# A change to a kernel

A Trainium2 kernel in raw Bass. Each change is traced through the code before it is run; then its result is given, and at the end why.

## The inputs

From the reference program:

~~~python
D_MODEL = 2048
BATCH = 1
SEQ = 512
DEPTH = 1
CHUNK = 64
N_BRANCH = 4
BRANCH_W = D_MODEL // 4
GMLP_BLOCK = 128
GMLP_GROUPS = 4
GMLP_GW = BRANCH_W // GMLP_GROUPS
HEAD_DIM = 64
N_Q_HEADS = BRANCH_W // HEAD_DIM
N_KV_HEADS = 2
Q_PER_KV = N_Q_HEADS // N_KV_HEADS
WINDOW = 128
WIN_CHUNKS = WINDOW // CHUNK
POOL_WINDOWS = (2, 4, 8, 16)
POOL_GROUPS = 4
POOL_GW = BRANCH_W // POOL_GROUPS
POOL_OUT_GW = D_MODEL // POOL_GROUPS
CONV_W = 31
D_FF = -(-8 * D_MODEL // (3 * 256)) * 256
IN_A = 2 * BRANCH_W
IN_B_Q = N_Q_HEADS * HEAD_DIM
IN_B_KV = N_KV_HEADS * HEAD_DIM
IN_B = IN_B_Q + 2 * IN_B_KV
IN_C = BRANCH_W
IN_D = 2 * BRANCH_W
D_IN = IN_A + IN_B + IN_C + IN_D
NEG = float(np.finfo(np.float32).min)
kernel_name = "hybrid_gated_parallel_mixers_chunk_causal"
_drawn_inputs = setup_inputs
def setup_inputs(seed: int = 0) -> dict:
    key = jax.random.key(seed)
    ks = jax.random.split(key, 32)
    L, D = DEPTH, D_MODEL
    def nrm(k, shape, scale):
        return jax.random.normal(k, shape, jnp.float32) * scale
    def gain(k, shape):
        return 1.0 + nrm(k, shape, 0.05)
    return {
        "x": nrm(ks[0], (BATCH, SEQ, D), 1.0),
        "norm_mix_pre": gain(ks[1], (L, D)),
        "norm_mix_post": gain(ks[2], (L, D)),
        "norm_ffn_pre": gain(ks[3], (L, D)),
        "norm_ffn_post": gain(ks[4], (L, D)),
        "w_in": nrm(ks[5], (L, D, D_IN), D ** -0.5),
        "a_vnorm_g": gain(ks[6], (L, BRANCH_W)),
        "a_vnorm_b": nrm(ks[7], (L, BRANCH_W), 0.02),
        "a_w_s": nrm(ks[8], (L, GMLP_GROUPS, GMLP_BLOCK, GMLP_BLOCK), GMLP_BLOCK ** -0.5),
        "a_b_s": gain(ks[9], (L, GMLP_GROUPS, GMLP_BLOCK)),
        "a_w_out": nrm(ks[10], (L, BRANCH_W, D), BRANCH_W ** -0.5),
        "b_sinks": nrm(ks[11], (L, N_Q_HEADS), 0.5),
        "b_w_out": nrm(ks[12], (L, BRANCH_W, D), BRANCH_W ** -0.5),
        "c_w_map": nrm(ks[13], (L, POOL_GROUPS, POOL_GW, POOL_OUT_GW), POOL_GW ** -0.5),
        "c_scale": gain(ks[14], (L, D)),
        "d_w_dw": nrm(ks[15], (L, CONV_W, BRANCH_W), CONV_W ** -0.5),
        "d_b_dw": nrm(ks[16], (L, BRANCH_W), 0.02),
        "d_ln_g": gain(ks[17], (L, BRANCH_W)),
        "d_ln_b": nrm(ks[18], (L, BRANCH_W), 0.02),
        "d_w_out": nrm(ks[19], (L, BRANCH_W, D), BRANCH_W ** -0.5),
        "w_gate": nrm(ks[20], (L, N_BRANCH, D, D), D ** -0.5),
        "b_gate": nrm(ks[21], (L, N_BRANCH, D), 0.02),
        "w_o": nrm(ks[22], (L, D, D), D ** -0.5),
        "w_ffn_in": nrm(ks[23], (L, D, 2 * D_FF), D ** -0.5),
        "w_ffn_out": nrm(ks[24], (L, D_FF, D), D_FF ** -0.5),
    }
def setup_inputs(seed=0):
    import zlib
    import numpy as np
    out = dict(_drawn_inputs(seed))
    spreads = {}
    factors = {'a_vnorm_g': 3.343,
     'a_vnorm_b': 8.0,
     'a_b_s': 3.03,
     'b_sinks': 8.0,
     'd_b_dw': 3.766,
     'd_ln_g': 2.732,
     'd_ln_b': 8.0,
     'b_gate': 8.0}
    for name, (base, spread) in spreads.items():
        noise = np.random.default_rng([zlib.crc32(name.encode()), seed]).standard_normal(out[name].shape)
        drawn = base * np.exp(spread * noise) if base else spread * noise
        out[name] = __import__('jax').numpy.asarray(drawn.astype(out[name].dtype))
    for name, factor in factors.items():
        out[name] = (out[name] * factor).astype(out[name].dtype)
    return out
~~~

## The kernel

This version passes the check below. Parts that the changes do not touch are left out, as marked.

~~~python
from contextlib import ExitStack
import numpy as np
import concourse.bass as bass
from concourse import mybir
F32 = mybir.dt.float32
F16 = mybir.dt.float16
I32 = mybir.dt.int32
ALU = mybir.AluOpType
ACT = mybir.ActivationFunctionType
AX = mybir.AxisListType
P = 128
D = 2048
S = 512
HS = S // 2
KT = D // P
KP = KT // 2
BW = 512
BT = BW // P
# ... lines 19 to 34 left out
FFN_BANK = (0, 2, 4, 0)
WSCALE = 256.0
UNSCALE = 1.0 / WSCALE
UW = KP * P
STAGES, RING = 8, 4
SU = 7
N_IN = 13
PAIRS = KT // 2
C_D, C_B, C_AV, C_AU, C_C = 0, 4, 7, 9, 11
BRANCHES = (3, 1, 0, 2)
PLAIN_O, PLAIN_FFN = 2, 4
# ... lines 46 to 53 left out
E_UNIT = [O_UNIT[c] - 1 for c in range(PAIRS - 4, PAIRS)]
# ... lines 55 to 57 left out
U_END = U_X + SU * NX
# ... lines 59 to 62 left out
E_G, E_O = N_IN, N_IN + 4
E_F = E_O + PAIRS
UNIT_AT, UNIT_W, UNIT_SUMS, FREED = [], [], [], []
# ... lines 66 to 71 left out
def strassen_units(cs, width=UW, order=range(7)):
# ... lines 73 to 110 left out
DONE = [None] * U_END
FIRST_FFN = [(E_UNIT + [U_F + i for i in range(4)])[n] for n in (0, 4, 1, 5, 2, 3, 6, 7)]
for n, u in enumerate([u for u in range(U_F) if u not in E_UNIT] + FIRST_FFN + list(range(U_F + 4, U_END))):
    DONE[u] = n + 1
RING_UNITS = [u for u in range(U_END) if u not in E_UNIT]
WSLOT, WPREV = {u: n % RING for n, u in enumerate(RING_UNITS)}, dict(zip(RING_UNITS[RING:], RING_UNITS))
V_PRE, V_POST, V_FPRE, V_FPOST, V_CS = 0, KT, 2 * KT, 3 * KT, 4 * KT
V_BG = 5 * KT
V_DW = V_BG + 4 * KT
V_DB = V_DW + CONV_W * BT
V_LG = V_DB + BT
V_LB = V_LG + BT
NV = V_LB + BT
# ... lines 124 to 129 stand in the diff
    def up(self):
        self.n += 1
        return self.n
    def now(self):
        return self.n
def at(base, per_turn=0, turn=None):
    return base if turn is None else turn * per_turn + base
def block_program(nc, x, w_in, w_gate, w_branch, w_c, w_o, w_ffn_in, w_ffn_out, vecs_d, rows_d, ws_d,
                  out, x2_spill, t_spill, y_spill):
    with ExitStack() as ctx:
        def sb(name, shape, dt):
            return ctx.enter_context(nc.sbuf_tensor(name, shape, dt))
        def sem(name):
            return ctx.enter_context(nc.semaphore(name))
        K2 = KT * S
        b2 = BT * S
        stage = sb("stage", [P, STAGES, UW], F32)
        wq = sb("wq", [P, RING, 2, UW], F16)
        region_t = sb("region_t", [P, K2], F32)
        region_f = sb("region_f", [P, K2 + K2 + K2 // 2 + K2], F32)
        work = sb("work", [P, 2304], F32)
        vecs = sb("vecs", [P, NV], F32)
# ... lines 152 to 157 left out
        rinv_sb = sb("rinv_sb", [P, S], F32)
        std = sb("std", [P, S], F32)
# ... lines 160 to 166 left out
        def view(region, start, n, dt, pattern=None, **sizes):
            v = region[:, start:start + n]
            if dt != F32:
                v = v.bitcast(dt)
            return v.rearrange(pattern, **sizes) if pattern else v
        H, O, E, X = 0, K2, 2 * K2, 2 * K2 + K2 // 2
# ... lines 173 to 179 left out
        a_v = view(region_f, O, b2, F32, "p (k s) -> p k s", k=BT)
        key = view(region_f, O + 2 * b2, S, F16, "p (l s) -> p l s", l=2)
        val = view(region_f, O + 2 * b2 + S, S, F32)
# ... lines 183 to 188 left out
        E_UP = E + NR + BT * P + 2 * P
        sig1_0 = view(region_f, E_UP, S, F32)
# ... lines 191 to 193 left out
        x_in = view(region_f, X, K2, F32, "p (k s) -> p k s", k=KT)
        conv = view(region_f, X, b2, F32, "p (k s) -> p k s", k=BT)
        c_x = conv
        prob_t = view(region_f, X + b2, b2, F16, "p (u l m q) -> p u l m q", u=2, l=2, m=2)
        sig0_0 = view(region_f, X + b2 + HS, S, F32)
        t_h = view(region_f, O + 2 * b2, 4 * S, F32, "p (u q s) -> p u q s", u=2, q=4)
        a_vn = view(region_f, X + 2 * b2, b2, F32, "p (m c) -> p m c", m=NB)
        a_u = view(region_f, X + 3 * b2, b2, F32, "p (k s) -> p k s", k=BT)
        merged = view(region_f, X, K2, F16, SET, **set_sizes)
        h2 = merged
        f = view(region_f, 0, FP * 3 * HS, F16, "p (i q l s) -> p i q l s", i=FP, q=3, l=2)
        FREE = FP * 3 * HS
        f_pair = [view(region_f, FREE + j * 5 * HS, 5 * HS, F32, "p (q s) -> p q s", q=5) for j in range(2)]
# ... lines 207 to 213 stand in the diff
        tset = view(region_t, 0, K2, F16, "p (q i l s) -> p q i l s", q=4, i=KP, l=2)
        ffn = view(region_f, 0, K2, F32, "p (k s) -> p k s", k=KT)
        x2b = view(region_t, 0, K2, F32, "p (h k s) -> p h k s", h=2, k=KT)
        squares = view(work, 0, 4 * S, F32, "p (u s) -> p u s", u=4)
        copies = view(work, 0, 3 * HS, F32, "p (u s) -> p u s", u=3)
        cb = view(work, 3 * HS, 2 * S, F32, "p (t s) -> p t s", t=2)
        o_square = view(work, 3 * HS + 2 * S, S, F32)
# ... lines 221 to 232 left out
        psum = ctx.enter_context(nc.psum_tensor("psum", [P, 8, S], F32))
        rinv = psum[:, 6, :]
# ... lines 235 to 237 left out
        vecs_landed, rows_landed, ws_landed = sem("vecs_landed"), sem("rows_landed"), sem("ws_landed")
# ... lines 239 to 243 left out
        t_back = [[sem(f"t_back{p}_{q}") for q in range(4)] for p in range(3)]
        consts_ready, ident_zero, ident_ready, posi_ready = (
            sem("consts_ready"), sem("ident_zero"), sem("ident_ready"), sem("posi_ready"))
        cs_ready, wst_masked = sem("cs_ready"), sem("wst_masked")
        hi_ready, lo_ready, sums_made, unit_done = sem("hi_ready"), sem("lo_ready"), sem("sums_made"), sem("unit_done")
        copied, c_read, sig_ready, sig_used = sem("copied"), sem("c_read"), sem("sig_ready"), sem("sig_used")
        t_made, t_hi, t_lo, v_made = sem("t_made"), sem("t_hi"), sem("t_lo"), sem("v_made")
        evicted0, evicted1 = sem("evicted0"), sem("evicted1")
# ... lines 252 to 258 stand in the diff
            sem(n) for n in ("conv_done", "mean_done", "centered", "csq_ready", "var_done",
                             "cstd_ready", "cnorm_ready", "silu_ready", "d_hi", "d_lo"))
        vt_done, vt_ready, s_done, s_used, s_shift, exp_ready, prob_ready, pt_done, pt_ready = (
            sem(n) for n in ("vt_done", "vt_ready", "s_done", "s_used", "s_shift", "exp_ready",
                             "prob_ready", "pt_done", "pt_ready"))
        pv_done, b_hi, b_lo = sem("pv_done"), sem("b_hi"), sem("b_lo")
        qk_lo, vt_lo, pt_lo = sem("qk_lo"), sem("vt_lo"), sem("pt_lo")
# ... lines 266 to 270 left out
        y_used, merged_ready, m_hi, m_lo = (
            sem(n) for n in ("y_used", "merged_ready", "m_hi", "m_lo"))
# ... lines 273 to 286 left out
        def tile_set(s, k):
            return s[:, :, k % 2, k // 2, :, :]
        block = ctx.enter_context(nc.Block())
        @block.sync
        def _(sp):
            def load(q, src, width=UW):
                if PREV[q] is not None:
                    sp.wait_ge(lo_ready, FREED[PREV[q]])
                sp.dma_start(stage[:, SLOT[q], 0:width], src).then_inc(landed[SLOT[q]], 16)
# ... lines 296 to 302 stand in the diff
            for q in range(8, 4 * N_IN):
                load(q, w_in[q])
            q = 4 * N_IN
            for jj in range(PAIRS):
                for j, b in enumerate(BRANCHES):
                    for i in range(4):
                        load(q + i, w_gate[jj, j, i])
# ... lines 310 to 427 left out
        def _(pool):
# ... lines 429 to 443 left out
            pool.wait_ge(ident_ready, 1)
            pool.wait_ge(posi_ready, 1)
# ... lines 446 to 452 stand in the diff
            for g in range(BT):
                if g >= 2:
                    pool.wait_ge(win_used, g - 1)
                src = c_x[:, g, :]
                for k in range(g + 1):
                    d = 1 << k
                    dst = squares[:, 2 * (g % 2) + (g - k) % 2, :]
                    nc.gpsimd.tensor_copy(dst[:, 0:d], src[:, 0:d]).then_inc(pool_step, 1)
                    step.up()
                    last = nc.gpsimd.tensor_tensor(dst[:, d:S], src[:, d:S], src[:, 0:S - d], ALU.add)
                    last.then_inc(pool_step, 1)
                    pool.wait_ge(pool_step, step.up())
                    src = dst
# ... lines 466 to 494 left out
            for i, first, n, half in POOL_ADDS:
                pool.wait_ge(y_scaled, i + 1)
                some = x2_part(first, n, half)
                nc.gpsimd.tensor_tensor(some, some, part(ffn, first, n, half), ALU.add).then_inc(y_pool, 1)
        @block.scalar
        def _(act):
            def hi(u):
                q = UNIT_AT[u]
                if UNIT_SUMS[u]:
                    act.wait_ge(sums_made, UNIT_SUMS[u])
                else:
                    act.wait_ge(landed[SLOT[q]], LANDS[q])
                if u in E_UNIT:
                    dst = wq_e[:, E_UNIT.index(u), 0, 0:UNIT_W[u]]
                elif 4 <= u < 8:
                    dst = wq_t[:, u - 4, 0, 0:UNIT_W[u]]
                else:
                    dst = wq[:, WSLOT[u], 0, 0:UNIT_W[u]]
                    if u >= RING:
                        act.wait_ge(unit_done, DONE[WPREV[u]])
                nc.scalar.activation(dst, stage[:, SLOT[q], 0:UNIT_W[u]], ACT.Copy, scale=WSCALE).then_inc(hi_ready, 1)
            def hi_chunk(n):
                for q in range(4 * n, 4 * n + 4):
                    act.wait_ge(landed[q % STAGES], 16 * (q // STAGES + 1))
# ... lines 519 to 530 stand in the diff
            def norm_root(i, src, done, value, eps=RMS_EPS):
                act.wait_ge(done, value)
                nc.scalar.activation(rms[:, i, :], src, ACT.Sqrt, scale=1.0 / D, bias=eps).then_inc(rms_ready, 1)
            def load_sqrt_table():
# ... lines 535 to 553 stand in the diff
                nc.scalar.activation(prob[:, u % 2, :, lo_key:], prob[:, u % 2, :, lo_key:], ACT.Exp).then_inc(exp_ready, 1)
                nc.scalar.activation(smax[:, 1, :], smax[:, 1, :], ACT.Exp).then_inc(exp_ready, 1)
            def evict_prob_t(u):
# ... lines 557 to 560 left out
                nc.scalar.activation(prob_t[:, u % 2, 0, m0:, :], psum[:, 4 + m0:6, :], ACT.Copy).then_inc(pt_ready, 1)
# ... lines 562 to 567 left out
            def tasks(k):
# ... lines 569 to 583 left out
                if k in (18, 19):
                    act.wait_ge(cnorm_ready, 1)
                    for i in range(2 * (k - 18), 2 * (k - 18) + 2):
                        nc.scalar.activation(conv[:, i, :], conv[:, i, :], ACT.Silu,
                                             scale=vecs[:, V_LG + i:V_LG + i + 1],
                                             bias=vecs[:, V_LB + i:V_LB + i + 1]).then_inc(silu_ready, 1)
                if k == 19:
                    act.wait_ge(silu_ready, BT)
                    nc.scalar.activation(d_out[:, :, 0, :], conv[:, :, :], ACT.Copy).then_inc(d_hi, 1)
                if k == 25:
                    act.wait_ge(lnvar_ready, NB)
                    nc.scalar.activation(lnrs[:, :], lnmv[:, :, 1], ACT.Sqrt, bias=LN_EPS).then_inc(lnstd_ready, 1)
                if k == 29:
                    act.wait_ge(au_ready, BT)
                    nc.scalar.activation(a_out[:, :, 0, :], a_u[:, :, :], ACT.Copy).then_inc(a_hi, 1)
                if k == 32:
# ... lines 600 to 634 stand in the diff
                act.wait_ge(t_made, i + 1)
                nc.scalar.activation(tset[:, :, i, 0, :], t_h[:, i % 2], ACT.Copy).then_inc(t_hi, 1)
            def first_gate(j):
# ... lines 638 to 659 stand in the diff
            def merged_high(jj):
                act.wait_ge(merged_ready, jj + 1)
                for t in range(2):
                    nc.scalar.activation(merged[:, :, t, jj, 0, :], acc[:, t, :].rearrange("p (h s) -> p h s", h=2),
                                         ACT.Copy).then_inc(m_hi, 1)
            def keep_product(u, cs, i):
                act.wait_ge(unit_done, DONE[u])
# ... lines 667 to 669 left out
            def gate(jj, j):
                b, u, cs = BRANCHES[j], U_G + GU * (jj - 1) + (SU + 1) * j, CS_G + 4 * (jj - 1) + j
                col = V_BG + b * KT + 2 * jj
# ... lines 673 to 679 left out
                hi(u + 7)
# ... lines 681 to 691 stand in the diff
                    gate(jj, j)
            def t_high_merged(i):
                act.wait_ge(t_made, KP + i + 1)
                nc.scalar.activation(tset[:, :, i, 0, :], t_m[i % 3], ACT.Copy).then_inc(t_hi, 1)
            act.wait_ge(unit_done, DONE[U_O - 4])
# ... lines 697 to 699 left out
            def norm_tile(u, dst, gain, j, sums):
# ... lines 701 to 705 left out
                nc.scalar.activation(dst[:, j, :], psum[:, t, :], ACT.Copy,
                                     scale=vecs[:, gain + j:gain + j + 1]).then_inc(evicted1 if t else evicted0, 1)
# ... lines 708 to 919 left out
        def _(dve):
            step, adds = Count(), Count()
            V = nc.vector
            def lo(u):
                q, w = UNIT_AT[u], UNIT_W[u]
                if u in E_UNIT:
                    slot = wq_e[:, E_UNIT.index(u)]
                elif 4 <= u < 8:
                    slot = wq_t[:, u - 4]
                else:
                    slot = wq[:, WSLOT[u]]
                dve.wait_ge(hi_ready, u + 1)
                V.scalar_tensor_tensor(out=slot[:, 1, 0:w], in0=stage[:, SLOT[q], 0:w], scalar=WSCALE,
                                       in1=slot[:, 0, 0:w], op0=ALU.mult, op1=ALU.subtract).then_inc(lo_ready, 1)
            def lo_chunk(n):
                slots = wq_t if n % 2 else wq
                dve.wait_ge(hi_ready, 4 * n + 4)
                V.scalar_tensor_tensor(out=slots[:, :, 1, :], in0=stage[:, 4 * (n % 2):4 * (n % 2) + 4, :], scalar=WSCALE,
                                       in1=slots[:, :, 0, :], op0=ALU.mult, op1=ALU.subtract).then_inc(lo_ready, 4)
# ... lines 939 to 992 left out
            dve.wait_ge(dve_step, step.now())
            V.reciprocal(poolfix[:, :, :], poolfix[:, :, :]).then_inc(dve_step, 1)
            dve.wait_ge(dve_step, step.up())
            for g, w in enumerate(POOL_WINDOWS):
                ins = V.tensor_scalar(poolfix[:, g, :], poolfix[:, g, :], float(w), None, ALU.mult)
# ... lines 998 to 1034 stand in the diff
                keys = 2 * P - k0
                pu = prob[:, u % 2, :, k0:]
# ... lines 1037 to 1040 left out
                bank = psum[:, 2:4, :].rearrange("p b (k j) -> p (b k) j", k=2)[:, :, k0:]
# ... lines 1042 to 1059 left out
                V.tensor_tensor(smax[:, 2, :], smax[:, 2, :], smax[:, 1, :], ALU.add).then_inc(dve_step, 1)
# ... lines 1061 to 1063 left out
                V.reciprocal(smax[:, 3, :], smax[:, 2, :]).then_inc(dve_step, 1)
                dve.wait_ge(dve_step, step.up())
# ... lines 1066 to 1076 stand in the diff
                                ALU.subtract).then_inc(vt_lo, 1)
            def probs_low(u):
                m0 = 0 if u >= 2 else 1
                dve.wait_ge(pt_ready, u + 1)
                V.tensor_tensor(prob_t[:, u % 2, 1, m0:, :], psum[:, 4 + m0:6, :], prob_t[:, u % 2, 0, m0:, :],
                                ALU.subtract).then_inc(pt_lo, 1)
# ... lines 1083 to 1113 left out
            def tasks(k):
# ... lines 1115 to 1166 left out
                if k == 30:
                    dve.wait_ge(a_hi, 1)
                    V.tensor_tensor(a_out[:, :, 1, :], a_u[:, :, :], a_out[:, :, 0, :], ALU.subtract).then_inc(a_lo, 1)
                if k in (27, 31):
                    for g, w in list(enumerate(POOL_WINDOWS))[0 if k == 27 else 2:2 if k == 27 else 4]:
                        dve.wait_ge(win_ready, g + 1)
                        V.scalar_tensor_tensor(out=c_x[:, g, :], in0=squares[:, 2 * (g % 2), :], scalar=1.0 / w,
                                               in1=c_x[:, g, :], op0=ALU.mult, op1=ALU.subtract).then_inc(win_used, 1)
# ... lines 1175 to 1194 stand in the diff
                i = 2 * (4 * jj + j)
                dve.wait_ge(unit_done, DONE[y_unit])
                if j == 0 and jj >= 1:
                    dve.wait_ge(m_lo, 2 * jj)
                for t in range(2):
                    c = V_CS + 2 * jj + t
                    scale = vecs[:, c:c + 1] if BRANCHES[j] == 2 else UNSCALE
# ... lines 1202 to 1234 left out
            for j in range(4):
                B, k = U_G0 + 5 * j, 2 * (N_IN + j)
                tasks(k)
                lo(B + 4)
# ... lines 1239 to 1241 left out
                    make_s3(U_G, 0)
                lo(B + 5)
# ... lines 1244 to 1249 stand in the diff
                    h_sums(3 * j + 2)
                if j < 3:
                    h_t_low(3 * j + 1)
                else:
                    make_s2(U_G, 0)
                    make_s1(U_G, 0)
# ... lines 1256 to 1264 stand in the diff
                dve.wait_ge(m_lo, 2 * i + 2)
                if i >= 3:
                    dve.wait_ge(t_lo, KP + i - 2)
                V.tensor_tensor(t.rearrange("p (h r) s -> p h r s", h=2), merged[:, :, :, i, 0, :], merged[:, :, :, i, 1, :],
                                ALU.add).then_inc(dve_step, 1)
                dve.wait_ge(dve_step, step.up())
# ... lines 1271 to 1276 stand in the diff
                lo(u + 4)
                lo(u + 5)
# ... lines 1279 to 1282 left out
                if following:
                    make_s3(*following)
# ... lines 1285 to 1295 stand in the diff
                if j == 1 and 3 <= jj < 6:
                    m_sums(jj - 3)
                lo(u + 11)
                dve.wait_ge(sig_ready, 2 * cs + 2)
                merge(jj, j, u + SU, (cb[:, 0, :], cb[:, 1, :]))
# ... lines 1301 to 1435 left out
            def x_low(i):
                t_low(i, t_ffn[:, i % 2], 2 * KP + i + 1)
# ... lines 1438 to 1631 left out
        def _(pe):
            mm = nc.tensor.matmul
            def three(bank, w, w_at, x_hi, x_lo, start, stop):
                to = psum[:, bank, :]
                if len(x_hi.shape) == 3:
                    to = to.rearrange("p (h s) -> p h s", h=2)
                mm(to, w[:, 0, w_at:w_at + P], x_hi, start=start, stop=False)
                mm(to, w[:, 0, w_at:w_at + P], x_lo, start=False, stop=False)
                return mm(to, w[:, 1, w_at:w_at + P], x_hi, start=False, stop=stop)
# ... lines 1641 to 1662 left out
            def keep_clock(n):
                for _ in range(n):
                    mm(psum[:, 4, 0:P], ones[:, :], ident[:, :], start=True, stop=True)
# ... lines 1666 to 1679 left out
            def gather_others(half):
                some = slice(2 * half, 2 * half + 2)
# ... lines 1682 to 1692 left out
            def spread_half(half):
                pe.wait_ge(irms_ready, 5 - half)
                for m in (2 * half, 2 * half + 1):
                    last = mm(psum[:, RINV_BANK[half], m * P:m * P + P], irms[:, 3, m:m + 1].to_broadcast([P, P]), ident[:, :],
# ... lines 1697 to 1706 stand in the diff
                                  skip_group_check=True)
                last.then_inc(sum_ready, 1)
            def spread(i, bank=6):
                pe.wait_ge(irms_ready, i + 1)
                for m in range(NB):
                    last = mm(psum[:, bank, m * P:m * P + P], irms[:, i, m:m + 1].to_broadcast([P, P]), ident[:, :],
                              start=True, stop=True)
                last.then_inc(rinv_ready, 1)
            def first_chunk():
                for k in range(KT):
                    if k % 4 == 0:
                        pe.wait_ge(lo_ready, k // 4 + 1)
                    pe.wait_ge(h_lo, k + 1)
                    xk = tile_set(h, k)
                    for t in range(2):
# ... lines 1722 to 1727 stand in the diff
                for k, c in ([(k, c) for k in range(FFN_TURNS) for c in range(2)] +
                             [(k, c) for c in range(2) for k in range(FFN_TURNS, KT)]):
                    if c == 0:
                        pe.wait_ge(h_lo, KT + k + 1)
                    if k % 4 == 0:
                        pe.wait_ge(lo_ready, (U_F + k // 4 if c else E_UNIT[k // 4]) + 1)
                    xk = tile_set(h2, k)
# ... lines 1735 to 1746 left out
            def scores(u):
# ... lines 1748 to 1752 left out
                for p in range(4):
                    to = psum[:, 2 + p // 2, (p % 2) * 2 * P + k0:(p % 2) * 2 * P + 2 * P]
# ... lines 1755 to 1786 left out
            def tasks(k):
# ... lines 1788 to 1807 left out
                    heads(k - 18)
# ... lines 1809 to 1815 stand in the diff
                    for i in range(BT):
                        last = nc.tensor.transpose(psum[:, 7, i * P:i * P + P], a_v[:, i, m * P:m * P + P], ident[:, :])
# ... lines 1818 to 1826 left out
            def branch(u, j, g):
                b = BRANCHES[j]
                src, kts = ((a_out, BT), (b_out, BT), (c_out, 1), (d_out, BT))[b]
# ... lines 1830 to 1838 left out
            def strassen(s, u, cs, first=False, units=0, chunks=0, turn=None):
# ... lines 1840 to 1854 left out
                pe.wait_ge(lo_ready, at(u + 5, units, turn))
                pe.wait_ge(copied, at(3 * cs + 2, 3 * chunks, turn))
                product(u + 4, Q1, lambda i: tset[:, 0, i], False)
                pe.wait_ge(lo_ready, at(u + 6, units, turn))
                product(u + 5, Q4, lambda i: s[:, 1, 1, i], True)
                pe.wait_ge(lo_ready, at(u + 7, units, turn))
                pe.wait_ge(c_read, at(3 * cs + 1, 3 * chunks, turn))
# ... lines 1862 to 1884 stand in the diff
                u, n = U_G0 + 5 * j, N_IN + j
                pe.wait_ge(evicted0, E_G + j)
                plain_tile(u, 0, h, wq)
                tasks(2 * n + 1)
                pe.wait_ge(evicted1, E_G + j)
# ... lines 1890 to 2049 left out
    w_in = np.concatenate([_by_k(proj[:, order[:2 * P]]), _halves(proj[:, order[2 * P:]])]).reshape(-1, P, UW)
# ... lines 2051 to 2069 left out
    vecs = np.concatenate([by_tile(a[n][0]) for n in (
        "norm_mix_pre", "norm_mix_post", "norm_ffn_pre", "norm_ffn_post", "c_scale", "b_gate",
        "d_w_dw", "d_b_dw", "d_ln_g", "d_ln_b")], axis=1)
# ... lines 2073 to 2089 left out
~~~

## The check

Each version is built for the chip and then run in the instruction-level simulator with its race detector on. The run must end, and the outputs must be finite and agree with the reference within bounds. A version can fail by a data race, a semaphore race, a deadlock, NaN or inf, wrong values, a read of memory that it has not written, or a refusal by the build. The simulator fills memory that was never written with NaN and refuses most reads of bytes that still belong to an earlier tile. The race detector takes semaphore waits and drains, with what follows from them, as order. Queue order serves between TensorE's matmuls and transposes, except in the row-tile case below; on another engine it does not order a compute instruction's write after an earlier compute instruction's read, whatever the distance. It also counts as data races, when nothing orders them, two engines on one PSUM bank and 32-partition quadrant, reads included; two matmuls from different row tiles of one tiling mode into one bank and quadrant; and two Pool instructions in which different Q7 cores both read or both write the same 16 partitions, the cores being counted from each operand's start partition. A wait on an engine's compute instruction covers its earlier compute instructions. Most reads of SBUF or PSUM bytes last written under another tensor's name are refused, padding included.

## Change 1, to the kernel above

~~~diff
--- before.py
+++ after.py
@@ -124,6 +124,7 @@
 R_VG, R_VB, R_BS, R_SK = 0, BW, 2 * BW, 3 * BW
 NR = 3 * BW + 8
 HALF0, HALF1 = slice(0, 64), slice(64, 128)
+SQ_SLOT = (0, 1, 2, 3, 1, 2, 3, 1)
 class Count:
     def __init__(self):
         self.n = 0
@@ -207,7 +208,7 @@
         f_sums = view(region_f, FREE + 10 * HS, 4 * HS, F16, "p (q l s) -> p q l s", q=4, l=2)
         f_sums_words = view(region_f, FREE + 10 * HS, 4 * HS, F32, "p (q s) -> p q s", q=4)
         spare = stage[:, 1:4, :].rearrange("p u n -> p (u n)")
-        x_squares = view(region_t, 0, K2, F32, "p (k s) -> p k s", k=KT)
+        x_squares = view(region_t, 0, 2 * b2, F32, "p (u k s) -> p u k s", u=4, k=2)
         query = view(region_t, 0, b2, F16, "p (k l s) -> p k l s", k=BT, l=2)
         prob = view(region_t, b2, b2, F32, "p (u k j) -> p u k j", u=2, k=4)
         wq_t = view(region_t, 2 * b2, 2 * b2, F16, "p (u l n) -> p u l n", u=4, l=2)
@@ -252,7 +253,8 @@
         x_squared, sq_ready, sq_used = sem("x_squared"), sem("sq_ready"), sem("sq_used")
         sum_ready, rms_ready, rinv_ready = sem("sum_ready"), sem("rms_ready"), sem("rinv_ready")
         irms_ready, rinv_copied = sem("irms_ready"), sem("rinv_copied")
-        xr_ready, h_hi, h_lo = sem("xr_ready"), sem("h_hi"), sem("h_lo")
+        h_hi, h_lo, rinv_scaled = sem("h_hi"), sem("h_lo"), sem("rinv_scaled")
+        gate_open, qk_hi, gelu_ready, gate_scaled = sem("gate_open"), sem("qk_hi"), sem("gelu_ready"), sem("gate_scaled")
         mix_scaled = sem("mix_scaled")
         glu_ready = sem("glu_ready")
         conv_done, mean_done, centered, csq_ready, var_done, cstd_ready, cnorm_ready, silu_ready, d_hi, d_lo = (
@@ -296,7 +298,9 @@
             sp.dma_start(vecs[:, :], vecs_d).then_inc(vecs_landed, 16)
             for i in range(PAIRS):
                 sp.dma_start(x_in[:, 2 * i:2 * i + 2, :], x[:, 2 * i:2 * i + 2, :]).then_inc(x_landed[i], 16)
-            for q in range(8):
+                if i % 2 == 0:
+                    load(i // 2, w_in[i // 2])
+            for q in range(4, 8):
                 load(q, w_in[q])
             sp.dma_start(rows, rows_d.partition_broadcast(P)).then_inc(rows_landed, 16)
             sp.dma_start(wst, ws_d).then_inc(ws_landed, 16)
@@ -446,7 +450,7 @@
             nc.gpsimd.memset(wst[HALF1, :, 0:CHUNK], 0.0).then_inc(wst_masked, 1)
             pool.wait_ge(wst_masked, 1)
             for i in range(BT):
-                pool.wait_ge(evicted1, i + 1)
+                pool.wait_ge(gate_open, i + 1)
                 nc.gpsimd.tensor_tensor(glu[:, i, :], squares[:, 2 * (i % 2), :], squares[:, 2 * (i % 2) + 1, :],
                                         ALU.mult).then_inc(glu_ready, 1)
             pool.wait_ge(evicted1, C_C + 2)
@@ -519,12 +523,6 @@
                 act.wait_ge(unit_done, DONE[4 * (n - 2) + 3])
                 dst = (wq_t if n % 2 else wq)[:, :, 0, :]
                 nc.scalar.activation(dst, stage[:, 4 * (n % 2):4 * (n % 2) + 4, :], ACT.Copy, scale=WSCALE).then_inc(hi_ready, 4)
-            def evict0(u, dst, func=ACT.Identity, **kw):
-                act.wait_ge(unit_done, DONE[u])
-                nc.scalar.activation(dst, psum[:, 0, :], func, scale=UNSCALE, **kw).then_inc(evicted0, 1)
-            def evict1(u, dst, func=ACT.Identity, **kw):
-                act.wait_ge(unit_done, DONE[u])
-                nc.scalar.activation(dst, psum[:, 1, :], func, scale=UNSCALE, **kw).then_inc(evicted1, 1)
             def mean_root(src, n, eps, done, value, ready):
                 act.wait_ge(done, value)
                 nc.scalar.activation(std[:, :], src, ACT.Sqrt, scale=1.0 / n, bias=eps).then_inc(ready, 1)
@@ -535,19 +533,39 @@
                 nc.scalar.activation(warm[:, :], ones[:, 0:1], ACT.Sqrt).then_inc(act_step, 1)
             act.wait_ge(consts_ready, 1)
             load_sqrt_table()
-            for b in range(PAIRS):
+            act.wait_ge(vecs_landed, 16)
+            def x_high(b):
                 act.wait_ge(x_landed[b], 16)
-                for k, n in ((2 * b, 2),) if b < PAIRS - 1 else ((KT - 2, 1), (KT - 1, 1)):
-                    nc.scalar.activation(x_squares[:, k:k + n, :], x_in[:, k:k + n, :], ACT.Square).then_inc(x_squared, 1)
-            for u in range(3):
+                for k in (2 * b, 2 * b + 1):
+                    nc.scalar.activation(tile_set(h, k)[:, :, 0, :], x_in[:, k, :].rearrange("p (h s) -> p h s", h=2),
+                                         ACT.Copy, scale=vecs[:, V_PRE + k:V_PRE + k + 1]).then_inc(h_hi, 1)
+            def x_square(b):
+                if b >= 4:
+                    act.wait_ge(sq_used, b - 3)
+                nc.scalar.activation(x_squares[:, SQ_SLOT[b], :, :], x_in[:, 2 * b:2 * b + 2, :], ACT.Square).then_inc(x_squared, 1)
+            x_high(0)
+            hi(0)
+            x_high(1)
+            x_square(0)
+            x_high(2)
+            hi(1)
+            x_square(1)
+            x_high(3)
+            x_square(2)
+            x_high(4)
+            hi(2)
+            x_high(5)
+            x_square(3)
+            x_high(6)
+            hi(3)
+            x_high(7)
+            x_square(4)
+            hi(4)
+            for b in range(5, PAIRS):
+                x_square(b)
+            for u in range(5, 8):
                 hi(u)
             norm_root(0, psum[:, 7, 0:NB], sum_ready, 1)
-            for k in range(KT):
-                if k == 12:
-                    hi(3)
-                act.wait_ge(xr_ready, k + 1 if k < 2 else 2 * (k // 2) + 2)
-                nc.scalar.activation(tile_set(h, k)[:, :, 0, :], squares[:, k % 4, :].rearrange("p (h s) -> p h s", h=2),
-                                     ACT.Copy, scale=vecs[:, V_PRE + k:V_PRE + k + 1]).then_inc(h_hi, 1)
             def exp_part(u):
                 act.wait_ge(s_shift, u + 1)
                 lo_key = 0 if u >= 2 else P
@@ -600,35 +618,34 @@
                     act.wait_ge(win_used, BT)
                     act.wait_ge(t_lo, KP)
                     nc.scalar.activation(c_out[:, :, 0, :], c_x[:, :, :], ACT.Copy).then_inc(c_hi, 1)
-            def evictions(n):
+            def finish(n, t):
+                if C_B + 2 < n < C_C or n < C_B + 3 and (n >= C_B or t):
+                    act.wait_ge(evicted1 if t else evicted0, n + 1)
                 if n < C_B:
-                    if n >= 2:
-                        act.wait_ge(glu_ready, n - 1)
-                    return [(squares[:, 2 * (n % 2), :], ACT.Identity), (squares[:, 2 * (n % 2) + 1, :], ACT.Sigmoid)]
-                if n < C_B + 2:
-                    return [(query[:, 2 * (n - C_B) + t, 0, :], ACT.Identity) for t in range(2)]
-                if n == C_B + 2:
-                    return [(key[:, 0, :], ACT.Identity), (val, ACT.Identity)]
-                if n < C_C:
+                    if t:
+                        gate_in = squares[:, 2 * (n % 2) + 1, :]
+                        nc.scalar.activation(gate_in, gate_in, ACT.Sigmoid).then_inc(gate_open, 1)
+                elif n < C_B + 3:
+                    i = 2 * (n - C_B) + t
+                    if i <= BT:
+                        dst = query[:, i, 0, :] if i < BT else key[:, 0, :]
+                        nc.scalar.activation(dst, squares[:, i % BT, :], ACT.Copy).then_inc(qk_hi, 1)
+                elif n < C_C:
                     dst, i = (a_v, n - C_AV) if n < C_AU else (a_u, n - C_AU)
-                    return [(dst[:, 2 * i + t, :], ACT.Gelu) for t in range(2)]
-                if n == C_C:
-                    act.wait_ge(d_lo, 1)
-                return [(c_x[:, 2 * (n - C_C) + t, :], ACT.Identity) for t in range(2)]
-            for n in range(N_IN):
-                if n == 0:
-                    for u in range(4, 8):
-                        hi(u)
-                elif n + 1 < N_IN:
+                    tile = dst[:, 2 * i + t, :]
+                    nc.scalar.activation(tile, tile, ACT.Gelu).then_inc(gelu_ready, 1)
+            hi_chunk(2)
+            finish(0, 1)
+            for n in range(1, N_IN):
+                if 2 <= n < N_IN - 1:
                     hi_chunk(n + 1)
                 tasks(2 * n)
-                to = evictions(n)
-                evict0(4 * n + (3 if n == 0 else 1), *to[0])
+                finish(n, 0)
                 if n + 1 == N_IN:
                     hi(U_G0)
                     hi(U_G0 + 1)
                 tasks(2 * n + 1)
-                evict1(4 * n + 3, *to[1])
+                finish(n, 1)
             hi(U_G0 + 2)
             hi(U_G0 + 3)
             def t_high(i):
@@ -638,22 +655,21 @@
                 b, u, k = BRANCHES[j], U_G0 + 5 * j, 2 * (N_IN + j)
                 tasks(k)
                 hi(u + 4)
-                if j == 1:
-                    act.wait_ge(y_used, 2)
-                elif j >= 2:
-                    act.wait_ge(sig_used, 2 * (j - 1))
                 col = V_BG + b * KT
-                evict0(u + 1, sig0_0, ACT.Sigmoid, bias=vecs[:, col:col + 1])
                 hi(u + 5)
                 if j < 3:
                     t_high(3 * j)
+                act.wait_ge(evicted0, E_G + j + 1)
+                nc.scalar.activation(sig0_0, sig0_0, ACT.Sigmoid, bias=vecs[:, col:col + 1]).then_inc(gate_open, 1)
+                if j < 3:
                     t_high(3 * j + 1)
                 tasks(k + 1)
                 hi(u + 6)
-                evict1(u + 3, sig1_0, ACT.Sigmoid, bias=vecs[:, col + 1:col + 2])
                 hi(u + 7)
                 if j < 2:
                     t_high(3 * j + 2)
+                act.wait_ge(evicted1, E_G + j + 1)
+                nc.scalar.activation(sig1_0, sig1_0, ACT.Sigmoid, bias=vecs[:, col + 1:col + 2]).then_inc(gate_open, 1)
                 hi(u + 8)
             for j in range(4):
                 first_gate(j)
@@ -681,11 +697,11 @@
                 keep_product(u + 4, cs, 2)
                 hi(u + 8)
                 hi(u + 9)
-                act.wait_ge(c_read, 3 * cs + 2)
-                nc.scalar.activation(cb[:, 1, :], cb[:, 1, :], ACT.Sigmoid, scale=UNSCALE, bias=vecs[:, col + 1:col + 2]).then_inc(sig_ready, 1)
+                act.wait_ge(gate_scaled, 2 * cs + 1)
+                nc.scalar.activation(cb[:, 1, :], cb[:, 1, :], ACT.Sigmoid, bias=vecs[:, col + 1:col + 2]).then_inc(sig_ready, 1)
                 hi(u + 10)
-                act.wait_ge(c_read, 3 * cs + 3)
-                nc.scalar.activation(cb[:, 0, :], cb[:, 0, :], ACT.Sigmoid, scale=UNSCALE, bias=vecs[:, col:col + 1]).then_inc(sig_ready, 1)
+                act.wait_ge(gate_scaled, 2 * cs + 2)
+                nc.scalar.activation(cb[:, 0, :], cb[:, 0, :], ACT.Sigmoid, bias=vecs[:, col:col + 1]).then_inc(sig_ready, 1)
                 hi(u + 11)
             for jj in range(1, PAIRS):
                 for j in range(4):
@@ -998,37 +1014,68 @@
                 ins.then_inc(dve_step if g < 3 else posi_ready, 1)
                 if g < 3:
                     step.up()
-            dve.wait_ge(x_squared, 1)
-            for b in range(1, PAIRS - 1):
+            def x_low(b):
+                for k in (2 * b, 2 * b + 1):
+                    dve.wait_ge(h_hi, k + 1)
+                    hk = tile_set(h, k)
+                    V.scalar_tensor_tensor(out=hk[:, :, 1, :], in0=x_in[:, k, :].rearrange("p (h s) -> p h s", h=2),
+                                           scalar=vecs[:, V_PRE + k:V_PRE + k + 1], in1=hk[:, :, 0, :],
+                                           op0=ALU.mult, op1=ALU.subtract).then_inc(h_lo, 1)
+            def add_squares(b):
                 dve.wait_ge(x_squared, b + 1)
-                V.tensor_tensor(x_squares[:, 0:2, :], x_squares[:, 0:2, :], x_squares[:, 2 * b:2 * b + 2, :],
+                if b >= 2:
+                    dve.wait_ge(sq_used, b - 1)
+                V.tensor_tensor(x_squares[:, 0, :, :], x_squares[:, 0, :, :], x_squares[:, SQ_SLOT[b], :, :],
                                 ALU.add).then_inc(sq_used, 1)
-                dve.wait_ge(sq_used, b)
-            V.tensor_tensor(std[:, :], x_squares[:, 0, :], x_squares[:, 1, :], ALU.add).then_inc(sq_used, 1)
-            def scaled(k, n):
-                if k >= 4:
-                    dve.wait_ge(h_lo, k - 2)
-                V.tensor_tensor(squares[:, k % 4:k % 4 + n, :], x_in[:, k:k + n, :],
-                                rinv.unsqueeze(1).to_broadcast([P, n, S]), ALU.mult).then_inc(xr_ready, n)
+            x_low(0)
             lo(0)
+            x_low(1)
+            x_low(2)
             lo(1)
+            x_low(3)
+            add_squares(1)
+            x_low(4)
+            lo(2)
+            add_squares(2)
+            x_low(5)
+            x_low(6)
+            lo(3)
+            x_low(7)
+            add_squares(3)
+            lo(4)
+            for b in range(4, PAIRS - 1):
+                add_squares(b)
+            dve.wait_ge(sq_used, PAIRS - 2)
+            V.tensor_tensor(std[:, :], x_squares[:, 0, 0, :], x_squares[:, 0, 1, :], ALU.add).then_inc(sq_used, 1)
+            for u in range(5, 8):
+                lo(u)
             inverse_root(1)
-            lo(2)
-            scaled(0, 1)
-            scaled(1, 1)
-            for k in range(KT):
-                if k % 2 == 0 and 0 < k < KT - 2:
-                    scaled(k + 2, 2)
-                dve.wait_ge(xr_ready, 2 * (k // 2) + 2)
-                dve.wait_ge(h_hi, k + 1)
-                hk = tile_set(h, k)
-                V.scalar_tensor_tensor(out=hk[:, :, 1, :], in0=squares[:, k % 4, :].rearrange("p (h s) -> p h s", h=2),
-                                       scalar=vecs[:, V_PRE + k:V_PRE + k + 1], in1=hk[:, :, 0, :],
-                                       op0=ALU.mult, op1=ALU.subtract).then_inc(h_lo, 1)
-                if k == 0:
-                    scaled(2, 2)
-                if k == 11:
-                    lo(3)
+            V.tensor_scalar(rinv_sb[:, :], rinv, UNSCALE, None, ALU.mult).then_inc(rinv_scaled, 1)
+            dve.wait_ge(rinv_scaled, 1)
+            def scale_out(bank, dst, done):
+                V.tensor_tensor(dst, psum[:, bank, :], rinv_sb[:, :], ALU.mult).then_inc(done, 1)
+            def evict(n, t):
+                dve.wait_ge(unit_done, DONE[4 * n + (2 * t + 1 if n else 3)])
+                if n < C_B:
+                    if n >= 2:
+                        dve.wait_ge(glu_ready, n - 1)
+                    dst = squares[:, 2 * (n % 2) + t, :]
+                elif 2 * (n - C_B) + t <= BT:
+                    i = 2 * (n - C_B) + t
+                    dve.wait_ge(glu_ready, BT)
+                    if i == BT:
+                        dve.wait_ge(qk_lo, 1)
+                    dst = squares[:, i % BT, :]
+                elif n == C_B + 2:
+                    dst = val
+                elif n < C_C:
+                    dst = a_v[:, 2 * (n - C_AV) + t, :] if n < C_AU else a_u[:, 2 * (n - C_AU) + t, :]
+                else:
+                    dve.wait_ge(d_lo, 1)
+                    dst = c_x[:, 2 * (n - C_C) + t, :]
+                scale_out(t + (2 if n == 1 else 0), dst, evicted1 if t else evicted0)
+            evict(0, 0)
+            evict(0, 1)
             def softmax(u, meanwhile=None):
                 m = u // 2
                 k0 = 0 if m else P
@@ -1066,11 +1113,9 @@
                 V.tensor_tensor(pu, pu, smax[:, 3, :].unsqueeze(2).to_broadcast([P, 4, keys]),
                                 ALU.mult).then_inc(prob_ready, 1)
             def query_low(i):
-                t = i % 2
-                dve.wait_ge(evicted1 if t else evicted0, C_B + i // 2 + 1)
+                dve.wait_ge(qk_hi, i + 1)
                 dst = query[:, i, :, :] if i < BT else key
-                V.scalar_tensor_tensor(out=dst[:, 1, :], in0=psum[:, t, :], scalar=UNSCALE, in1=dst[:, 0, :],
-                                       op0=ALU.mult, op1=ALU.subtract).then_inc(qk_lo, 1)
+                V.tensor_tensor(dst[:, 1, :], squares[:, i % BT, :], dst[:, 0, :], ALU.subtract).then_inc(qk_lo, 1)
             def values_low():
                 dve.wait_ge(vt_ready, 1)
                 V.tensor_tensor(val_tok[:, 1, :, :], psum[:, 7, :].rearrange("p (m d) -> p m d", m=NB), val_tok[:, 0, :, :],
@@ -1175,20 +1220,22 @@
                 if k == 33:
                     dve.wait_ge(c_hi, 1)
                     V.tensor_tensor(c_out[:, :, 1, :], c_x[:, :, :], c_out[:, :, 0, :], ALU.subtract).then_inc(c_lo, 1)
-            for u in range(4, 8):
-                lo(u)
             for n in range(1, N_IN):
+                if n == 1:
+                    lo_chunk(2)
                 tasks(2 * n)
-                if n + 1 < N_IN:
-                    lo_chunk(n + 1)
-                    if n >= C_B and 2 * (n - C_B) <= BT:
-                        query_low(2 * (n - C_B))
-                else:
+                if n > C_B and 2 * (n - C_B) - 1 < BT:
+                    query_low(2 * (n - C_B) - 1)
+                if n == N_IN - 1:
                     lo(U_G0)
                     lo(U_G0 + 1)
+                elif n >= 2:
+                    lo_chunk(n + 1)
+                evict(n, 0)
                 tasks(2 * n + 1)
-                if n >= C_B and 2 * (n - C_B) < BT:
-                    query_low(2 * (n - C_B) + 1)
+                if n >= C_B and 2 * (n - C_B) <= BT:
+                    query_low(2 * (n - C_B))
+                evict(n, 1)
             lo(U_G0 + 2)
             lo(U_G0 + 3)
             def merge(jj, j, y_unit, sigs):
@@ -1244,6 +1291,10 @@
                 if j < 3:
                     h_sums(3 * j + 1)
                     h_t_low(3 * j)
+                dve.wait_ge(unit_done, DONE[B + 1])
+                if j:
+                    dve.wait_ge(sig_used, adds.now())
+                scale_out(0, sig0_0, evicted0)
                 tasks(k + 1)
                 lo(B + 6)
                 if j < 2:
@@ -1256,9 +1307,10 @@
                 lo(B + 7)
                 if j < 2:
                     h_t_low(3 * j + 2)
+                dve.wait_ge(unit_done, DONE[B + 3])
+                scale_out(1, sig1_0, evicted1)
                 lo(B + 8)
-                dve.wait_ge(evicted0, E_G + j + 1)
-                dve.wait_ge(evicted1, E_G + j + 1)
+                dve.wait_ge(gate_open, BT + 2 * j + 2)
                 merge(0, j, B + 4, (sig0_0, sig1_0))
             def m_sums(i):
                 t = t_m[i % 3]
@@ -1271,6 +1323,9 @@
                 sum_halves(t)
             def m_t_low(i):
                 t_low(i, t_m[i % 3], KP + i + 1)
+            def scale_gate(t, made):
+                dve.wait_ge(c_read, made)
+                V.tensor_tensor(cb[:, t, :], cb[:, t, :], rinv_sb[:, :], ALU.mult).then_inc(gate_scaled, 1)
             def gate(jj, j):
                 u, cs = U_G + GU * (jj - 1) + (SU + 1) * j, CS_G + 4 * (jj - 1) + j
                 following = (u + SU + 1, cs + 1) if cs + 1 < CS_O else None
@@ -1285,11 +1340,13 @@
                 lo(u + 7)
                 dve.wait_ge(sig_used, adds.now())
                 c22_c21(u, cs)
+                scale_gate(1, 3 * cs + 2)
                 lo(u + 8)
                 lo(u + 9)
                 if following:
                     make_s2(*following)
                 c12_c11(u, cs)
+                scale_gate(0, 3 * cs + 3)
                 if following:
                     make_s1(*following)
                 lo(u + 10)
@@ -1697,10 +1754,9 @@
                               start=True, stop=True)
                 last.then_inc(rinv_ready, 1)
             def first_sums():
-                for n, src in enumerate((x_squares[:, KT - 2, :], x_squares[:, KT - 1, :], std)):
-                    if n < 2:
-                        pe.wait_ge(x_squared, PAIRS + n)
-                    else:
+                pe.wait_ge(x_squared, PAIRS)
+                for n, src in enumerate((x_squares[:, SQ_SLOT[PAIRS - 1], 0, :], x_squares[:, SQ_SLOT[PAIRS - 1], 1, :], std)):
+                    if n == 2:
                         pe.wait_ge(sq_used, PAIRS - 1)
                     for m in range(NB):
                         last = mm(psum[:, 7, m:m + 1], src[:, m * P:m * P + P], ones[:, 0:1], start=n + m == 0, stop=n == 2,
@@ -1722,6 +1778,22 @@
                         last = three(t, wq[:, k // 4], (2 * (k % 4) + t) * P, xk[:, :, 0, :], xk[:, :, 1, :], k == 0, k == KT - 1)
                     if k % 4 == 3:
                         last.then_inc(unit_done, 1)
+            def second_chunk():
+                def some(u, t, tiles):
+                    pe.wait_ge(lo_ready, u + 1)
+                    for i in tiles:
+                        k = 2 * i + u % 2
+                        xk = tile_set(h, k)
+                        last = three(2 + t, wq_t[:, WSLOT[u]], i * P, xk[:, :, 0, :], xk[:, :, 1, :], k == 0, k == KT - 1)
+                    if tiles[-1] == KP - 1:
+                        last.then_inc(unit_done, 1)
+                some(4, 0, range(3))
+                first_sums()
+                some(4, 0, range(3, KP))
+                spread(0)
+                some(5, 0, range(KP))
+                some(6, 1, range(KP))
+                some(7, 1, range(KP))
             def first_ffn_chunks():
                 pe.wait_ge(evicted0, E_F)
                 pe.wait_ge(evicted1, E_F)
@@ -1809,7 +1881,7 @@
                 if 0 <= k - 21 < NB:
                     m = k - 21
                     if m == 0:
-                        pe.wait_ge(evicted1, C_AV + 2)
+                        pe.wait_ge(gelu_ready, BT)
                         pe.wait_ge(vt_lo, 1)
                     else:
                         pe.wait_ge(av_used, m)
@@ -1862,23 +1934,17 @@
                 product(u + 6, Q3, lambda i: s[:, 0, 1, i], False)
             pe.wait_ge(consts_ready, 4)
             pe.wait_ge(ident_ready, 1)
-            for b in range(2, PAIRS - 2):
-                pe.wait_ge(sq_used, b)
-                keep_clock(4)
-            first_sums()
-            spread(0)
-            keep_clock(6)
+            keep_clock(14)
+            pe.wait_ge(h_hi, 1)
+            keep_clock(4)
             first_chunk()
-            for n in range(1, N_IN):
+            second_chunk()
+            for n in range(2, N_IN):
                 slots = wq_t if n % 2 else wq
-                pe.wait_ge(evicted0, n)
-                if C_B < n <= C_B + 3:
-                    pe.wait_ge(qk_lo, 2 * (n - C_B) - 1)
+                pe.wait_ge(evicted0, n if n > 2 else 1)
                 plain_tile(4 * n, 0, h, slots)
                 tasks(2 * n + 1)
-                pe.wait_ge(evicted1, n)
-                if C_B < n <= C_B + 2:
-                    pe.wait_ge(qk_lo, 2 * (n - C_B))
+                pe.wait_ge(evicted1, n if n > 2 else 1)
                 plain_tile(4 * n + 2, 1, h, slots)
                 tasks(2 * n + 2)
             for j in range(4):
~~~

### Trace

1. The diff, hunk by hunk.
- `SQ_SLOT` is added. `x_squares` shrinks to `[P,4,2,512]` over `region_t` words 0..4096.
- `xr_ready` goes. `rinv_scaled`, `gate_open`, `qk_hi`, `gelu_ready` and `gate_scaled` come in.
- SP interleaves loads 0..3 with the x loads. Pool's GLU waits on `gate_open`.
- ACT loses `evict0/evict1`. It writes h from raw x times gain, squares into four slots, and applies functions in place.
- DVE makes the low halves of h from `x_in`, adds squares, fills `rinv_sb`, and evicts banks 0..3 itself. `query_low` reads `squares`, and `scale_gate` scales `cb`.
- First gates: DVE scales into `sig0_0/sig1_0`, and ACT applies Sigmoid there.
- PE: `first_chunk` runs before the sums, `second_chunk` uses banks 2 and 3, and the loop starts at n=2.

2. Space and aliasing. b2 = 2048 words, so `x_squares` ends at 4096, exactly where `wq_t` starts (`2 * b2`). Can `hi(4)` damage squares that are still needed? No, the ranges are disjoint. `query` and `prob` do overlap the squares, but the first query write is ACT's at n=4, after `norm_root` waited for `sum_ready`, and PE posts that after all its square reads.

3. Square slots. `x_square(4)` reuses slot 1 and waits `sq_used>=1`, which is `add_squares(1)`. b=5 reuses slot 2 and waits 2. b=6 reuses slot 3 and waits 3. b=7 reuses slot 1 and waits 4, the read of b=4. DVE adds b=1..6, each from b=2 waiting `sq_used>=b-1`. It then waits 6 and writes `std` with increment 7. PE reads slot 1 after `x_squared>=8` and `std` after `sq_used>=7`. The total covers b=0..6 through `std` and b=7 directly, each once.

4. Start-up order. Is there a cycle? ACT stops first at `x_square(4)` for `sq_used>=1`. DVE reaches `add_squares(1)` after `x_low(3)`, needing `h_hi>=8`, `hi_ready>=2` and `x_squared>=2`, all issued earlier on ACT. `lo(4)` needs `hi(4)`, whose predecessors need only `sq_used>=1`. `x_square(7)` needs `add_squares(4)`, which needs `x_squared>=5`. PE needs `lo_ready>=5` for `some(4, ...)`, then the sums. `norm_root` follows `hi(7)` on ACT, and `inverse_root(1)` follows `lo(7)` on DVE. No cycle.

5. Who orders the first reads? ACT waits `vecs_landed`, and DVE's `x_low` waits `h_hi`, so gains and `x_in` are both ordered. `rinv` was read before the change directly after `inverse_root(1)` and `lo(2)`, with only a SBUF-side wait absent. The body of `inverse_root` is left out, so its wait on `rinv_ready` cannot be quoted. The new read stands in the same place, and `rinv_sb` itself is covered by `dve.wait_ge(rinv_scaled, 1)`.

6. `second_chunk`. Units 4 and 5 fill bank 2 with even then odd k: start at k=0, stop at u=5, i=7, k=15. Units 6 and 7 do the same in bank 3. `WSLOT[4..7]` is 0..3, matching the index `u - 4`. `first_sums` uses bank 7 and `spread(0)` bank 6, so the open group in bank 2 keeps its bits. The Trainium skill's PSUM page confines a zero region to one bank and the written quadrants. `evict(1,t)` reads bank `t+2` after `DONE[5]` or `DONE[7]`.

7. Banks 0 and 1. PE at n=2 waits `evicted0>=1`, chunk 0's eviction. At n=3 it waits 3, which is `evict(2,0)`, since chunk 1 gave 2. At n=12 it waits 12, which is `evict(11,0)`. Bank 6 is safe because `evicted0>=1` follows the `rinv` read. PE `tasks(3)` and `tasks(4)` are no longer called. The printed task branches begin at 18 or later, but lines 1788 to 1807 are left out, so this stays unseen.

8. Chunk loop. ACT issues `hi_chunk(2)`, then `finish(0,1)`. DVE has already issued both evictions of chunk 0, then `lo_chunk(2)` at n=1. At n=2 ACT's `hi_chunk(3)` follows `finish(1,1)`, needing `evict(1,1)`, which precedes DVE's `lo_chunk(3)`. At n=11 both make chunk 12. n=12 makes `U_G0` and `U_G0 + 1`. Counts of `hi_ready` and `lo_ready` stay in unit order. The DVE tasks at 2n+1 now precede `evict(n,1)`; their early bodies are left out, and no printed line shows a dependency on it.

9. GLU and queries. Chunk 2 overwrites `squares[0]` after `glu_ready>=1`, chunk 3 overwrites `squares[2]` after 2. n=4 waits 4. Query tiles i=0..3 use slots 0..3. The key, i=4, reuses slot 0 after `qk_lo>=1`, and `query_low(0)` had waited `qk_hi>=1`, covering ACT's read. The five calls run 0; 1, 2; 3, 4 over n=4, 5, 6, giving `qk_lo` 1..5 in order. `evict(6,1)` takes the `val` branch.

10. Gelu in place. PE's transpose at task 21 waits `gelu_ready>=4`, the four `a_v` tiles. Could a consumer of `a_u` see pre-Gelu values? The A normalisation needs `lnstd_ready`, issued by ACT at k=25, after the last `a_u` Gelu at k=21. A consumer behind the mixed, normalised `a_vn` is therefore ordered, whatever its own `evicted` wait says. `c_x` is written after `d_lo>=1`, which followed ACT's `d_hi` read.

11. First gates. `gate_open` is 4 after GLU and 6, 8, 10, 12 after j=0..3, which is `BT + 2 * j + 2`. The write of `sig0_0` at j=1 deserves care. The removed ACT wait was `y_used>=2`, then `sig_used>=2*(j-1)`, so `adds.now()` is 0 at j=1 and that wait orders nothing after `merge(0,0)`'s reads. Is DVE queue order then the only order? No: `h_sums(4)` is issued between them. Its body is left out, but its printed twin `m_sums` waits `dve_step, step.up()` on its own new add, and a wait on a later DVE instruction covers the merge. At j=2 and 3 the waits are 2 and 4, also covering `sig1_0`. The overlap of `sig0_0` with `prob_t` closes with `unit_done` at B+1, later on PE than the head products.

12. First-gate deadlock. ACT waits `evicted0` before `t_high(3j+1)`, while DVE's `h_t_low(3j+1)` comes after its scale-out. `t_high(3j)` comes before ACT's wait and serves the `h_t_low(3j)` in front of the scale-out. `t_high(3j+2)` precedes ACT's `evicted1` wait, matching DVE. `hi(u+8)` precedes nothing that it needs. No cycle.

13. Later gates. `scale_gate(1, 3*cs+2)` and `scale_gate(0, 3*cs+3)` take the counts that ACT used before. ACT waits `gate_scaled` at `2*cs+1` and `2*cs+2`; `sig_ready` counts `2*cs+2` likewise, so `CS_G` is 0. `c12_c11` cannot read `cb[:,1]`, since ACT could already overwrite it then.

14. Values. The RMS factor is per token, a column factor of every product of h, and Strassen's sums of h are token-half combinations recombined before scaling. Each use in projections and gates gets `rinv*UNSCALE` once, before bias and nonlinearity. The branch products keep plain `UNSCALE`. The operands are legal: each PSUM-reading VectorE operation has one PSUM tensor, as the Trainium skill's PSUM page requires.

15. Weighing. No printed line gives a fault. The riskiest new access is the `sig0_0` write at j=1, closed by the `dve_step` wait expected in `h_sums(4)`. What remains is hidden: the skipped PE tasks, early DVE tasks, and other users of `rinv_sb` before the last gate. The forecast is a pass.

Verdict before the run: it passes the check (chance of passing: 76 in 100).

### Result

The version passed the check. It also gave the right result on a Trainium2 chip.

## Why change 1 passed

A near version deadlocked:

~~~text
DeadlockException: Deadlock detected!
simulate(): machine quiescent with 24 timeline(s) still parked — deadlock:
  core 0 I-12226: parked on SemWait { wait: SyncWait { sync_type: semaphore, id: 161, ant_name: Some("evicted0"), wait_mode: sem_ge_imm, wait_value: Some(14), wait_reg: None }, receive_overhead_ns: 12 }
  core 0 I-1263: parked on SemWait { wait: SyncWait { sync_type: semaphore, id: 215, ant_name: Some("win_used"), wait_mode: sem_ge_imm, wait_value: Some(1), wait_reg: None }, receive_overhead_ns: 35 }
[cut]
~~~

From that version to this one:

~~~diff
--- before.py
+++ after.py
@@ -657,17 +657,18 @@
                 hi(u + 4)
                 col = V_BG + b * KT
-                act.wait_ge(evicted0, E_G + j + 1)
-                nc.scalar.activation(sig0_0, sig0_0, ACT.Sigmoid, bias=vecs[:, col:col + 1]).then_inc(gate_open, 1)
                 hi(u + 5)
                 if j < 3:
                     t_high(3 * j)
+                act.wait_ge(evicted0, E_G + j + 1)
+                nc.scalar.activation(sig0_0, sig0_0, ACT.Sigmoid, bias=vecs[:, col:col + 1]).then_inc(gate_open, 1)
+                if j < 3:
                     t_high(3 * j + 1)
                 tasks(k + 1)
                 hi(u + 6)
-                act.wait_ge(evicted1, E_G + j + 1)
-                nc.scalar.activation(sig1_0, sig1_0, ACT.Sigmoid, bias=vecs[:, col + 1:col + 2]).then_inc(gate_open, 1)
                 hi(u + 7)
                 if j < 2:
                     t_high(3 * j + 2)
+                act.wait_ge(evicted1, E_G + j + 1)
+                nc.scalar.activation(sig1_0, sig1_0, ACT.Sigmoid, bias=vecs[:, col + 1:col + 2]).then_inc(gate_open, 1)
                 hi(u + 8)
             for j in range(4):
~~~

The easiest place to break is the order on the Scalar queue inside `first_gate`.

For each j, the Vector queue issues `lo(B + 5)`, and for j < 3 also `h_t_low(3 * j)`, before `scale_out(0, sig0_0, evicted0)`. The printed `lo` waits `hi_ready, u + 1`. So ACT must issue `hi(u + 5)` before it may wait on `evicted0, E_G + j + 1`, and this version does. `t_high(3 * j)` likewise stands before that wait, and `hi(u + 7)` and `t_high(3 * j + 2)` stand before the `evicted1` wait.

The near version put the `evicted0` wait ahead of `hi(u + 5)`. At j=0, ACT waited for 13 + 0 + 1 = 14, the increment of a `scale_out` queued behind `lo(B + 5)`, which waited for ACT. The message shows a wait for `evicted0` to reach 14. It names no engine, and PE's `pe.wait_ge(evicted0, E_G + j)` at j=1 also asks for 14, but either wait lacks the same increment. The `win_used` wait for 1 is Pool's at g=2. DVE makes that increment in `tasks(27)`, behind the stuck `scale_out`. No DVE wait stands in the part of the message shown; the printed `lo` and the order of the two queues give that side of the cycle. The near version's `evicted1` placement, before `hi(u + 7)`, closes a second cycle of this kind; not run past the first.

The rule comes from the code's in-order queues and waits, and the deadlock message shows its effect.

The trace in hindsight. The forecast was right. Step 12 decides it: it compared the two queues in the first gates and paired `t_high(3j)` with the `h_t_low(3j)` ahead of the scale-out. It left out the plainest edges, `hi(u + 5)` before `lo(B + 5)` and `hi(u + 7)` before `lo(B + 7)`, and step 15 ranked another access as riskiest.

One sentence of step 14 is false as written: the branch products do not all keep plain `UNSCALE`, since `merge` takes `vecs[:, c:c + 1]` as the scale where `BRANCHES[j] == 2`. The change does not touch that line, so the forecast does not suffer. Step 11 guessed the body of `h_sums` from `m_sums`, and took `adds` from the unprinted `merge`. Steps 5, 7, 8 and 13 rested partly on left-out lines: `inverse_root`, PE and DVE tasks, and `c12_c11`. The pass settles for the simulator that these hide no failure, and the chip run gave the right result. Neither shows which unseen wait orders the `sig0_0` write at j=1.

To carry over. When an eviction moves to another engine's queue, list everything that engine issues before the eviction, and check that the engine now waiting for it has already issued each `hi` and `t_high` those instructions need.
